# A change to a kernel

A Trainium2 kernel in Tile. Each change is traced through the code before it is run; then its result is given, and at the end why.

## The inputs

From the reference program:

~~~python
D_MODEL = 1024
BATCH = 1
SEQ = 1024
DEPTH = 2
CHUNK = 64
N_MIXERS = 2
FOX_HEADS = 8
FOX_HEAD_DIM = D_MODEL // FOX_HEADS
Q_BLOCK = 128
RET_HEADS = 4
RET_QK_DIM = D_MODEL // RET_HEADS
RET_V_DIM = 2 * D_MODEL // RET_HEADS
D_FF = -(-8 * D_MODEL // (3 * 256)) * 256
ROPE_BASE = 10000.0
EPS = 1e-6
N_FOX_LAYERS = (DEPTH + 1) // 2
N_RET_LAYERS = DEPTH // 2
kernel_name = "fox_retnet_interleaved_trunk"
_drawn_inputs = setup_inputs
def setup_inputs(seed: int = 0) -> dict:
    key = jax.random.key(seed)
    ks = jax.random.split(key, 12)
    f32 = jnp.float32
    x = jax.random.normal(ks[0], (BATCH, SEQ, D_MODEL), f32)
    norm_mix = 1.0 + 0.02 * jax.random.normal(ks[1], (DEPTH, D_MODEL), f32)
    norm_ffn = 1.0 + 0.02 * jax.random.normal(ks[2], (DEPTH, D_MODEL), f32)
    fox_w_in = jax.random.normal(ks[3], (N_FOX_LAYERS, D_MODEL, 3 * D_MODEL + FOX_HEADS), f32) * D_MODEL ** -0.5
    fox_b_f = 3.0 + 0.5 * jax.random.normal(ks[4], (N_FOX_LAYERS, FOX_HEADS), f32)
    fox_w_out = jax.random.normal(ks[5], (N_FOX_LAYERS, D_MODEL, D_MODEL), f32) * D_MODEL ** -0.5
    ret_w_in = jax.random.normal(ks[6], (N_RET_LAYERS, D_MODEL, 6 * D_MODEL), f32) * D_MODEL ** -0.5
    ret_w_out = jax.random.normal(ks[7], (N_RET_LAYERS, 2 * D_MODEL, D_MODEL), f32) * (2 * D_MODEL) ** -0.5
    ffn_w_in = jax.random.normal(ks[8], (DEPTH, D_MODEL, 2 * D_FF), f32) * D_MODEL ** -0.5
    ffn_w_out = jax.random.normal(ks[9], (DEPTH, D_FF, D_MODEL), f32) * D_FF ** -0.5
    final_norm = 1.0 + 0.02 * jax.random.normal(ks[10], (D_MODEL,), f32)
    return {"x": x, "norm_mix": norm_mix, "norm_ffn": norm_ffn,
            "fox_w_in": fox_w_in, "fox_b_f": fox_b_f, "fox_w_out": fox_w_out,
            "ret_w_in": ret_w_in, "ret_w_out": ret_w_out,
            "ffn_w_in": ffn_w_in, "ffn_w_out": ffn_w_out, "final_norm": final_norm}
def setup_inputs(seed=0):
    import zlib
    import numpy as np
    out = dict(_drawn_inputs(seed))
    spreads = {}
    factors = {}
    for name, (base, spread) in spreads.items():
        noise = np.random.default_rng([zlib.crc32(name.encode()), seed]).standard_normal(out[name].shape)
        drawn = base * np.exp(spread * noise) if base else spread * noise
        out[name] = __import__('jax').numpy.asarray(drawn.astype(out[name].dtype))
    for name, factor in factors.items():
        out[name] = (out[name] * factor).astype(out[name].dtype)
    return out
~~~

## The kernel

This version passes the check below. Parts that the changes do not touch are left out, as marked.

~~~python
from contextlib import ExitStack
import numpy as np
import concourse.bass as bass
import concourse.bass_isa as bass_isa
import concourse.tile as tile
from concourse import mybir
from concourse._compat import with_exitstack
F32 = mybir.dt.float32
F32R = mybir.dt.float32r
AF = mybir.ActivationFunctionType
ALU = mybir.AluOpType
PSUM = bass.MemoryType.PSUM
DRAM = bass.MemoryType.DRAM
P = 128
S = 1024
D = 1024
KT = D // P
H = 512
TB = S // P
EPS = 1e-6
FOX_HEADS = 8
RET_HEADS = 4
DFF = 2816
FT = DFF // P
CHUNK = 64
VF0 = 256 + FOX_HEADS
@with_exitstack
def trunk(ctx, tc, nc, d, out):
    cp = ctx.enter_context(tc.tile_pool(name="cp", bufs=1))
    yp = ctx.enter_context(tc.tile_pool(name="yp", bufs=16))
    dp = ctx.enter_context(tc.tile_pool(name="dp", bufs=1, space=DRAM))
    def const(name, shape):
        t = cp.tile(shape, F32, tag=name, name=name)
        nc.sync.dma_start(t, d[name])
        return t
    ones = cp.tile([P, P], F32, tag="ones", name="ones")
    nc.gpsimd.memset(ones, 1.0)
    zero = cp.tile([P, P], F32, tag="zero", name="zero")
    nc.scalar.activation(zero, ones, AF.Copy, scale=0.0)
    gains = cp.tile([P, 5, KT], F32, tag="gains", name="gains")
    nc.scalar.dma_start(gains, d["gains"])
    R = cp.tile([P, S], F32, tag="R", name="R")
    cnt = [0]
    def nm(s):
        cnt[0] += 1
        return f"{s}_{cnt[0]}"
    def small(shape, tag, bufs=2):
        return cp.tile(shape, F32, tag=tag, name=nm(tag), bufs=bufs)
    def wload(src, width=512):
        st = wp.tile([P, 512 + 16], F32, tag="st", name=nm("st"), bufs=2)[:, :width]
        nc.sync.dma_start(st, src)
        hi = wp.tile([P, 512 + 16], F32R, tag="wh", name=nm("wh"))[:, :width]
        lo = wp.tile([P, 512 + 16], F32R, tag="wl", name=nm("wl"))[:, :width]
        nc.scalar.copy(hi, st)
        nc.vector.tensor_tensor(lo, st, hi.bitcast(F32), op=ALU.subtract)
        return hi, lo
    def wtile(src, nk):
        parts = []
        for k in range(0, nk, 4):
            n = min(4, nk - k)
            hi, lo = wload(src[:, k * P:(k + n) * P], n * P)
            parts += [(hi[:, j * P:(j + 1) * P], lo[:, j * P:(j + 1) * P]) for j in range(n)]
        return parts
    def split(hi, lo, src):
        nc.scalar.copy(hi, src)
        nc.vector.tensor_tensor(lo, src, hi.bitcast(F32), op=ALU.subtract)
    def xtile():
        return (ap_.tile([P, S], F32R, tag="xh", name=nm("xh")),
                ap_.tile([P, S], F32R, tag="xl", name=nm("xl")))
    def mm3(ps, wts, acts, cols, first=True, last=True):
        n = len(wts)
        for k in range(n):
            wh, wl = wts[k]
            xh, xl = acts[k]
            nc.tensor.matmul(ps, wh, xh[:, cols], start=(first and k == 0), stop=False)
            nc.tensor.matmul(ps, wh, xl[:, cols], start=False, stop=False)
            nc.tensor.matmul(ps, wl, xh[:, cols], start=False, stop=(last and k == n - 1))
    HALF = (slice(0, H), slice(H, S))
    class Norm:
        def __init__(self, gi, pool, tag, acc_tag, bufs=2):
            self.gi, self.pool, self.tag, self.bufs = gi, pool, tag, bufs
            self.acc = [pool.tile([P, H], F32, tag=acc_tag, name=nm("acc"), bufs=2) for _ in range(2)]
            self.xg = []
            self.n = [0, 0]
        def feed(self, kt, halves, hi_lo=True):
            if hi_lo:
                g = gains[:, self.gi, kt:kt + 1]
                hi, lo = xtile()
                for h in range(2):
                    nc.scalar.activation(hi[:, HALF[h]], halves[h], AF.Copy, scale=g)
                    nc.vector.scalar_tensor_tensor(lo[:, HALF[h]], halves[h], g, hi[:, HALF[h]].bitcast(F32),
                                                   op0=ALU.mult, op1=ALU.subtract)
                self.xg.append((hi, lo))
        def square(self, h, src):
            if self.n[h] == 0:
                nc.scalar.activation(self.acc[h], src, AF.Square)
            else:
                q = self.pool.tile([P, H], F32, tag=self.tag, name=nm("sq"), bufs=self.bufs)
                nc.scalar.activation(q, src, AF.Square)
                nc.vector.tensor_tensor(self.acc[h], self.acc[h], q, op=ALU.add)
            self.n[h] += 1
    def rsqrt(v, n, r2=None):
        sd = small([P, n], "rs_a")
        nc.scalar.activation(sd, v, AF.Sqrt)
        r = small([P, n], "rs_b")
        nc.vector.reciprocal(r, sd)
        t = small([P, n], "rs_c")
        nc.vector.tensor_tensor(t, r, r, op=ALU.mult)
        nc.vector.tensor_tensor(t, t, v, op=ALU.mult)
        nc.vector.tensor_scalar(t, t, -0.5, 1.5, op0=ALU.mult, op1=ALU.add)
        if r2 is None:
            r2 = small([P, n], "rs_d")
        nc.vector.tensor_tensor(r2, r, t, op=ALU.mult)
        return r2
    def colsum(acc, mp, mtag):
        ps = mp.tile([P, H], F32, tag=mtag, name=nm("cs"))
        for b in range(4):
            nc.tensor.matmul(ps[:, b:b + 1], acc[:, b * P:(b + 1) * P], ones[:, 0:1], start=True, stop=True)
        return ps
    def rows(col, mp, mtag):
        ps = mp.tile([P, H], F32, tag=mtag, name=nm("rw"))
        for b in range(4):
            nc.tensor.matmul(ps[:, b * P:(b + 1) * P], col[:, b:b + 1].to_broadcast([P, P]), ident,
                             start=True, stop=True)
        return ps
    def rms(norm, mp, mtag, halves=(0, 1)):
        rc = small([P, TB], "rcol", 2)
        for h in halves:
            ps = colsum(norm.acc[h], mp, mtag)
            v = small([P, 4], "rv")
            nc.vector.tensor_scalar(v, ps[:, 0:4], 1.0 / D, EPS, op0=ALU.mult, op1=ALU.add)
            rsqrt(v, 4, rc[:, 4 * h:4 * h + 4])
        for h in halves:
            ps = rows(rc[:, 4 * h:4 * h + 4], mp, mtag)
            nc.scalar.copy(R[:, HALF[h]], ps)
        return rc
    xd = [dp.tile([P, S], F32, tag=f"xd{k}", name=f"xd{k}") for k in range(KT)]
    xd2 = [dp.tile([P, S], F32, tag=f"xe{k}", name=f"xe{k}") for k in range(KT)]
    with ExitStack() as fs:
        fp = fs.enter_context(tc.tile_pool(name="fox", bufs=2, reuse_waits="tile"))
        ap_ = fs.enter_context(tc.tile_pool(name="xg", bufs=KT, reuse_waits="tile"))
        wp = fs.enter_context(tc.tile_pool(name="wp", bufs=5, reuse_waits="tile"))
        mp = fs.enter_context(tc.tile_pool(name="foxp", bufs=1, space=PSUM, reuse_waits="tile"))
        od = [[dp.tile([P, S], F32, tag=f"od{h}{s}", name=f"od{h}{s}") for s in "hl"] for h in range(FOX_HEADS)]
        def mm_ps():
            return mp.tile([P, H], F32, tag="mm", name=nm("mm"), bufs=3)
        def half(tag, bufs=2):
            if tag in ("t", "x"):
                return yp.tile([P, H], F32, tag="y", name=nm(tag))
            return fp.tile([P, H], F32, tag=tag, name=nm(tag), bufs={"rec": 1, "o": 1}.get(tag, bufs))
        norm = Norm(0, fp, "acc", "mx")
        wk0 = None
        x0 = []
        for kt in range(KT):
            xs = []
            for h in range(2):
                t = half("t", 9)
                nc.sync.dma_start(t, d["xT"][:, kt, HALF[h]])
                xs.append(t)
            norm.feed(kt, xs)
            x0.append(xs)
            if kt == 0:
                wk0 = wtile(d["fox_qk"][1], KT)
        xg = norm.xg
        def proj_head(idx, evac):
            w = wk0 if idx == 1 else wtile(d["fox_qk"][idx], KT)
            for h in range(2):
                ps = mm_ps()
                mm3(ps, w, xg, HALF[h])
                evac(h, ps)
        def k_head(h):
            kh = fp.tile([P, S], F32R, tag="kh", name=nm("kh"))
            kl = fp.tile([P, S], F32R, tag="kl", name=nm("kl"))
            proj_head(2 * h + 1, lambda b, ps: split(kh[:, HALF[b]], kl[:, HALF[b]], ps))
            return kh, kl
        def q_head(h):
            qh = fp.tile([P, S], F32R, tag="qh", name=nm("qh"))
            ql = fp.tile([P, S], F32R, tag="ql", name=nm("ql"))
            def evac(b, ps):
                t = half("qf")
                nc.vector.tensor_tensor(t, ps, R[:, HALF[b]], op=ALU.mult)
                split(qh[:, HALF[b]], ql[:, HALF[b]], t)
            proj_head(2 * h, evac)
            return qh, ql
        def v_pair(p, rc):
            ws = []
            wid = VF0 if p == 0 else 256
            src = d["fox_v0"] if p == 0 else d["fox_v"][p - 1]
            for k in range(0, KT, 2):
                hi, lo = wload(src[:, k * wid:(k + 2) * wid], 2 * wid)
                ws += [(hi[:, j * wid:(j + 1) * wid], lo[:, j * wid:(j + 1) * wid]) for j in range(2)]
            vs = []
            z = small([P, TB, FOX_HEADS], "fz", 1) if p == 0 else None
            for b in range(TB):
                ps = mm_ps()
                tk = slice(b * P, (b + 1) * P)
                for k in range(KT):
                    xh, xl = xg[k]
                    wh, wl = ws[k]
                    nc.tensor.matmul(ps[:, :wid], xh[:, tk], wh, start=(k == 0), stop=False)
                    nc.tensor.matmul(ps[:, :wid], xh[:, tk], wl, start=False, stop=False)
                    nc.tensor.matmul(ps[:, :wid], xl[:, tk], wh, start=False, stop=(k == KT - 1))
                vh = fp.tile([P, 256], F32R, tag="vh", name=nm("vh"), bufs=12)
                vl = fp.tile([P, 256], F32R, tag="vl", name=nm("vl"), bufs=12)
                r = rc[:, b:b + 1]
                nc.scalar.activation(vh, ps[:, :256], AF.Copy, scale=r)
                nc.vector.scalar_tensor_tensor(vl, ps[:, :256], r, vh.bitcast(F32), op0=ALU.mult, op1=ALU.subtract)
                if p == 0:
                    nc.vector.scalar_tensor_tensor(z[:, b, :], ps[:, 256:VF0], r, bf, op0=ALU.mult, op1=ALU.add)
                vs.append((vh, vl))
            return vs, z
        def decay_bias(z):
            n = TB * FOX_HEADS
            zz = z.rearrange("p b h -> p (b h)")
            m = small([P, n], "f_m", 1)
            sg = small([P, n], "f_sg", 1)
            s = small([P, n], "f_s", 1)
            s2 = small([P, n], "f_s2", 1)
            a = small([P, n], "f_a", 1)
            nc.vector.tensor_scalar(m, zz, -1.0, None, op0=ALU.mult)
            nc.vector.tensor_tensor(m, m, zz, op=ALU.min)
# ... lines 222 to 233 left out
            nc.vector.tensor_scalar(m, zz, 0.0, None, op0=ALU.min)
            lf = small([P, n], "f_lf", 1)
            nc.vector.scalar_tensor_tensor(lf, a, -2.0, m, op0=ALU.mult, op1=ALU.add)
            ps = mp.tile([P, H], F32, tag="ms", name=nm("c"))
            nc.tensor.matmul(ps[:, 0:n], tri, lf, start=True, stop=True)
            nc.tensor.matmul(ps[:, n:2 * n], ones, lf, start=True, stop=True)
            pre = small([P, TB + 1, FOX_HEADS], "f_pre", 1)
            nc.vector.memset(pre[:, 0, :], 0.0)
            for b in range(TB):
                nc.vector.tensor_tensor(pre[:, b + 1, :], pre[:, b, :],
                                        ps[:, n + b * FOX_HEADS:n + (b + 1) * FOX_HEADS], op=ALU.add)
            c = small([P, TB, FOX_HEADS], "f_c", 1)
            nc.vector.tensor_tensor(c, ps[:, 0:n].rearrange("p (b h) -> p b h", b=TB), pre[:, 0:TB, :], op=ALU.add)
            dk = []
            for qh in range(2):
                t = small([P, TB, FOX_HEADS], f"f_d{qh}", 1)
                for b in range(TB):
                    nc.vector.tensor_tensor(t[:, b, :], pre[:, 4 * qh + 2, :], c[:, b, :], op=ALU.subtract)
                dk.append(t)
            return dk
        last_o = []
        def attend(h, kk, qq, vs, dk, rks):
            kh, kl = kk
            qh_, ql_ = qq
            vc = slice((h % 2) * P, (h % 2 + 1) * P)
            for qb in range(2):
                nkb = 4 * qb + 4
                ts = []
                mx = half("mx")
                for kb in range(nkb):
                    dg = kb - 4 * qb
                    c0 = max(0, min(dg, 2)) * P
                    ps = mp.tile([P, H], F32, tag="st", name=nm("st"), bufs=2)
                    ks = slice(kb * P, (kb + 1) * P)
                    qs = slice(qb * H + c0, (qb + 1) * H)
                    nc.tensor.matmul(ps[:, c0:], kh[:, ks], qh_[:, qs], start=True, stop=False)
                    nc.tensor.matmul(ps[:, c0:], kh[:, ks], ql_[:, qs], start=False, stop=False)
                    nc.tensor.matmul(ps[:, c0:], kl[:, ks], qh_[:, qs], start=False, stop=True)
                    t = half("t", 9)
                    nc.scalar.activation(t[:, c0:], ps[:, c0:], AF.Identity, scale=rks[:, kb:kb + 1],
                                         bias=dk[qb][:, kb, h:h + 1])
                    if dg >= 0:
                        w = (dg + 1) * P - c0
                        nc.gpsimd.affine_select(t[:, c0:c0 + w], t[:, c0:c0 + w], pattern=[[1, w]],
                                                compare_op=ALU.is_ge, fill=-1e30, base=c0 - dg * P,
                                                channel_multiplier=-1)
                    if kb == 0:
                        if qb == 0:
                            nc.gpsimd.tensor_copy(mx, t)
                    elif kb == 1 and qb == 1:
                        nc.vector.tensor_tensor(mx, ts[0][0], t, op=ALU.max)
                    else:
                        nc.vector.tensor_tensor(mx[:, c0:], mx[:, c0:], t[:, c0:], op=ALU.max)
                    ts.append((t, c0))
                M = half("M")
                nc.gpsimd.partition_all_reduce(M, mx, channels=P, reduce_op=bass_isa.ReduceOp.max)
                pv = mp.tile([P, H], F32, tag="pv", name=nm("pv"), bufs=2)
                acc = half("acc")
                for kb, (t, c0) in enumerate(ts):
                    nc.vector.tensor_tensor(t[:, c0:], t[:, c0:], M[:, c0:], op=ALU.subtract)
                    nc.scalar.activation(t[:, c0:], t[:, c0:], AF.Exp)
                    ph = fp.tile([P, H], F32R, tag="ph", name=nm("ph"), bufs=3)
                    pl = fp.tile([P, H], F32R, tag="pl", name=nm("pl"), bufs=3)
                    split(ph[:, c0:], pl[:, c0:], t[:, c0:])
                    vh, vl = vs[kb]
                    nc.tensor.matmul(pv[:, c0:], vh[:, vc], ph[:, c0:], start=(kb == 0), stop=False)
                    nc.tensor.matmul(pv[:, c0:], vh[:, vc], pl[:, c0:], start=False, stop=False)
                    nc.tensor.matmul(pv[:, c0:], vl[:, vc], ph[:, c0:], start=False, stop=(kb == nkb - 1))
                    if kb == 0:
                        if qb == 0:
                            nc.gpsimd.tensor_copy(acc, t)
                    elif kb == 1 and qb == 1:
                        nc.vector.tensor_tensor(acc, ts[0][0], t, op=ALU.add)
                    else:
                        nc.vector.tensor_tensor(acc[:, c0:], acc[:, c0:], t[:, c0:], op=ALU.add)
                sm = half("M")
                nc.gpsimd.partition_all_reduce(sm, acc, channels=P, reduce_op=bass_isa.ReduceOp.add)
                rec = half("rec")
                nc.scalar.activation(rec, sm, AF.Ln)
                nc.scalar.activation(rec, rec, AF.Exp, scale=-1.0)
                nc.vector.tensor_tensor(sm, sm, rec, op=ALU.mult)
                nc.vector.scalar_tensor_tensor(rec, sm, 2.0, rec, op0=ALU.subtract, op1=ALU.mult)
# ... lines 316 to 322 left out
                oh = fp.tile([P, H], F32R, tag="ph", name=nm("oh"), bufs=3)
                ol = fp.tile([P, H], F32R, tag="pl", name=nm("ol"), bufs=3)
# ... lines 325 to 327 left out
        def reload(h):
            hi, lo = xtile()
            nc.sync.dma_start(hi.bitcast(F32), od[h][0])
            dma = nc.sync.dma_start(lo.bitcast(F32), od[h][1])
            reloads.append(dma.ins)
            return hi, lo
# ... lines 334 to 341 left out
        bf = cp.tile([P, FOX_HEADS], F32, tag="bf", name="bf")
# ... lines 343 to 357 left out
        norm = Norm(1, fp, "acc", "mx")
        xs = []
        for n in range(KT):
            w = wtile(d["fox_o"][n], KT)
            hv = []
            for b in range(2):
                tg, nb = (("mm", 3), ("mm", 3), ("mm", 3), ("st", 2), ("st", 2), ("pv", 2))[(2 * n + b) % 6]
                ps = mp.tile([P, H], F32, tag=tg, name=nm("op"), bufs=nb)
# ... lines 366 to 374 left out
    bp = ctx.enter_context(tc.tile_pool(name="big", bufs=56, reuse_waits="tile"))
    yq = ctx.enter_context(tc.tile_pool(name="yq", bufs=4, reuse_waits="tile"))
    sp = ctx.enter_context(tc.tile_pool(name="sp", bufs=6, reuse_waits="tile"))
    mp = ctx.enter_context(tc.tile_pool(name="mp", bufs=1, space=PSUM, reuse_waits="tile"))
    NB = 7
    def bu(s="b"):
        return bp.tile([P, H], F32R, tag="b", name=nm(s))
    def mm_ps():
        return mp.tile([P, H], F32, tag="mm", name=nm("mm"), bufs=NB)
    def qu(s):
        return yq.tile([P, H], F32, tag="q", name=nm(s))
    def bsplit(src, g=None):
        hi, lo = bu(), bu()
        if g is None:
            split(hi, lo, src)
        else:
            nc.scalar.activation(hi, src, AF.Copy, scale=g)
            nc.vector.scalar_tensor_tensor(lo, src, g, hi.bitcast(F32), op0=ALU.mult, op1=ALU.subtract)
        return hi, lo
    class Combos:
        NAMES = ("B11", "T2", "T1", "T3", "B21", "B22", "T4")
        def __init__(self, gi):
            self.gi = gi
            self.t = {n: [None] * 4 for n in self.NAMES}
            self.rest = []
        def feed(self, j, e, o, fresh=True):
            def gained(k, u):
                t = [qu("xg") if k == 0 else yu("xg") for _ in range(2)] if fresh else u
                for h in range(2):
                    nc.scalar.activation(t[h], u[h], AF.Copy, scale=gains[:, self.gi, k:k + 1])
                return t
            e, o = gained(2 * j, e), gained(2 * j + 1, o)
            t1 = sp.tile([P, H], F32, tag="sc", name=nm("t1"), bufs=4)
            t2 = sp.tile([P, H], F32, tag="sc", name=nm("t2"), bufs=4)
# ... lines 409 to 416 left out
        def finish(self):
            for n in self.NAMES[3:]:
                for j in range(4):
                    self.t[n][j] = bsplit(self.rest[j][n])
        def get(self, n):
            return self.t[n]
    class Stored:
        def __init__(self, name):
            self.d = {n: dp.tile([P, 4 * H], F32, tag=name + n, name=name + n) for n in Combos.NAMES}
            self.t = {}
        def put(self, j, e, o):
            t1, t2, t4 = qu("t1"), qu("t2"), qu("t4")
            nc.vector.tensor_tensor(t1, e[1], e[0], op=ALU.subtract)
            nc.vector.tensor_tensor(t2, o[1], t1, op=ALU.subtract)
            nc.vector.tensor_tensor(e[1], o[1], e[1], op=ALU.subtract)
            nc.vector.tensor_tensor(t4, o[0], t2, op=ALU.subtract)
            for n, t in zip(Combos.NAMES, (e[0], t2, t1, e[1], o[0], o[1], t4)):
                nc.sync.dma_start(self.d[n][:, j * H:(j + 1) * H], t)
        def get(self, n):
            if n not in self.t:
                self.t[n] = []
                for i in range(2):
                    st = sp.tile([P, 1024], F32, tag="st", name=nm("st"), bufs=5)
                    nc.sync.dma_start(st, self.d[n][:, i * 1024:(i + 1) * 1024])
                    self.t[n] += [bsplit(st[:, HALF[j]]) for j in range(2)]
            return self.t[n]
    def wsplit(src):
        hi = sp.tile([P, 512], F32R, tag="wh", name=nm("wh"))
        lo = sp.tile([P, 512], F32R, tag="wl", name=nm("wl"))
        split(hi, lo, src)
        return hi, lo
    class Blocks:
        def __init__(self, src):
            self.s1, self.ready = None, {}
            sts = []
            for i in range(2):
                st = sp.tile([P, 1024], F32, tag="st", name=nm("st"), bufs=5)
                nc.sync.dma_start(st, src[:, i * 1024:(i + 1) * 1024])
                sts.append(st)
            self.a11, self.a12 = sts[0][:, 0:512], sts[0][:, 512:1024]
            self.a21, self.a22 = sts[1][:, 0:512], sts[1][:, 512:1024]
        def sums(self, early=False):
            if early:
                self.s1, self.s2 = qu("s1"), qu("s2")
            else:
                self.s1 = sp.tile([P, 512], F32, tag="sc", name=nm("s1"), bufs=4)
                self.s2 = sp.tile([P, 512], F32, tag="sc", name=nm("s2"), bufs=4)
            nc.vector.tensor_tensor(self.s1, self.a21, self.a22, op=ALU.add)
            nc.vector.tensor_tensor(self.s2, self.s1, self.a11, op=ALU.subtract)
        def early(self):
            self.ready["A11"] = wsplit(self.a11)
            self.sums(True)
            self.ready["S2"] = wsplit(self.s2)
# ... lines 470 to 487 left out
    PRODUCTS = (("A11", "B11", "a"), ("S2", "T2", "b"), ("S1", "T1", "c"), ("S3", "T3", "b"),
                ("A12", "B21", "a"), ("S4", "B22", "c"), ("A22", "T4", "b"))
    def yu(s):
        return yp.tile([P, H], F32, tag="y", name=nm(s))
    class Products:
        def __init__(self, src, X):
            self.w, self.X, self.banks = src if isinstance(src, Blocks) else Blocks(src), X, {}
        def __call__(self, i):
            n, t, bk = PRODUCTS[i]
# ... lines 497 to 504 left out
            for j in range(4):
                js = slice(j * P, (j + 1) * P)
                th, tl = tt[j]
                f = new and j == 0
                nc.tensor.matmul(ps, hi[:, js], th, start=f, stop=False, skip_group_check=not new)
                nc.tensor.matmul(ps, hi[:, js], tl, start=False, stop=False, skip_group_check=not new)
                nc.tensor.matmul(ps, lo[:, js], th, start=False, stop=(j == 3), skip_group_check=not new)
    def pair_acc(src, X, y, first):
        prod = Products(src, X)
        banks = prod.banks
        if first:
            y.update({n: yu(n) for n in ("11", "12", "21", "22")}, p=qu("p"))
        def add(n, bk):
            nc.vector.tensor_tensor(y[n], banks[bk], y[n], op=ALU.add)
        def put(n, bk):
            nc.scalar.copy(y[n], banks[bk]) if first else add(n, bk)
        prod(0)
        put("p", "a")
# ... lines 523 to 534 left out
    def paired_out(wsrc, stored, scale_rows, xold):
        ys = [{} for _ in range(4)]
        out = [[None, None] for _ in range(KT)]
        for g, X in enumerate(stored):
            for n in range(4):
# ... lines 540 to 545 left out
                for i in range(2):
                    for h in range(2):
# ... lines 548 to 550 left out
                        xo = sp.tile([P, H], F32, tag="xo", name=nm("xo"), bufs=2)
# ... lines 552 to 555 left out
    def pair_T(src, X):
        prod = Products(src, X)
        banks = prod.banks
        prod(0)
        p1 = yu("p1")
        nc.scalar.copy(p1, banks["a"])
        prod(1)
        u2 = yu("u2")
        nc.vector.tensor_tensor(u2, banks["b"], p1, op=ALU.add)
        prod(2)
        prod(3)
        u3 = yu("u3")
        nc.vector.tensor_tensor(u3, banks["b"], p1, op=ALU.add)
        c22 = yu("c22")
        nc.vector.tensor_tensor(c22, banks["c"], u3, op=ALU.add)
        prod(4)
# ... lines 572 to 576 left out
    def pair_N(srcs, X):
        ws = [Blocks(s) for s in srcs]
        banks = {}
        def prod(n, t, bk):
            parts = [w.get(n) for w in ws]
            new = bk not in banks
            if new:
                banks[bk] = [mm_ps(), mm_ps()]
            for s in range(2):
                ps = banks[bk][s]
                for b in range(2):
                    o = ps[:, b * 256:(b + 1) * 256]
                    tk = slice((2 * s + b) * P, (2 * s + b + 1) * P)
                    for j in range(4):
                        hi, lo = parts[j // 2]
                        js = slice(j % 2 * 256, (j % 2 + 1) * 256)
                        th, tl = X.get(t)[j]
                        f = new and j == 0 and b == 0
# ... lines 595 to 598 left out
        prod(*PRODUCTS[0])
        p1 = [yu("p1"), yu("p1")]
        for s in range(2):
            nc.scalar.copy(p1[s], banks["a"][s])
        for w in ws:
            w.sums()
        prod(*PRODUCTS[1])
        u2, u3, c22 = [[yu(x), yu(x)] for x in ("u2", "u3", "c22")]
        for s in range(2):
            nc.vector.tensor_tensor(u2[s], banks["b"][s], p1[s], op=ALU.add)
        prod(*PRODUCTS[2])
        prod(*PRODUCTS[3])
        for s in range(2):
            nc.vector.tensor_tensor(u3[s], banks["b"][s], p1[s], op=ALU.add)
            nc.vector.tensor_tensor(c22[s], banks["c"][s], u3[s], op=ALU.add)
        prod(*PRODUCTS[4])
        prod(*PRODUCTS[5])
        for s in range(2):
            nc.vector.tensor_tensor(u2[s], banks["c"][s], u2[s], op=ALU.add)
        prod(*PRODUCTS[6])
        for s in range(2):
            nc.vector.tensor_tensor(p1[s], banks["b"][s], p1[s], op=ALU.add)
            nc.scalar.copy(u3[s], banks["a"][s])
        return u3, u2, p1, c22
    def wtile2(src, nk):
        parts = []
        for k in range(0, nk, 4):
            n = min(4, nk - k)
            st = sp.tile([P, 1024], F32, tag="st", name=nm("st"), bufs=5)
            nc.sync.dma_start(st[:, :n * P], src[:, k * P:(k + n) * P])
            hi = sp.tile([P, 512], F32R, tag="wh", name=nm("wh"))
            lo = sp.tile([P, 512], F32R, tag="wl", name=nm("wl"))
            split(hi[:, :n * P], lo[:, :n * P], st[:, :n * P])
            parts += [(hi[:, j * P:(j + 1) * P], lo[:, j * P:(j + 1) * P]) for j in range(n)]
        return parts
    def mm_u(ps, wts, acts, h):
        n = len(wts)
        for k in range(n):
            wh, wl = wts[k]
            xh, xl = acts[k][h]
            nc.tensor.matmul(ps, wh, xh, start=(k == 0), stop=False)
            nc.tensor.matmul(ps, wh, xl, start=False, stop=False)
            nc.tensor.matmul(ps, wl, xh, start=False, stop=(k == n - 1))
    def load_units(src, gate=None):
        r = []
        st = sp.tile([P, 1024], F32, tag="st", name=nm("st"), bufs=5)
        nc.sync.dma_start(st, src)
        if gate is not None:
            gt = sp.tile([P, 1024], F32, tag="st", name=nm("st"), bufs=5)
            nc.sync.dma_start(gt, gate)
            nc.vector.tensor_tensor(st, st, gt, op=ALU.mult)
        for h in range(2):
            r.append(bsplit(st[:, HALF[h]]))
        return r
    def out_proj(wsrc, y, acts, xnew, gi, nextw):
        norm = Norm(gi, sp, "sc", "sacc", 4)
        X = Combos(gi)
        for n in range(KT):
            if n == KT - 2:
                nw = Blocks(nextw)
                nw.early()
            w = wtile2(wsrc[n, :, -len(acts) * P:], len(acts))
            for h in range(2):
                ps = mm_ps()
                mm_u(ps, w, acts, h)
                u = y[n][h]
                nc.vector.tensor_tensor(u, ps, u, op=ALU.add)
                norm.square(h, u)
                nc.sync.dma_start(xnew[n][:, HALF[h]], u)
            if n % 2:
                X.feed(n // 2, y[n - 1], y[n])
        X.finish()
        return X, norm, nw
    def ffn(i, X, nrm, xold, xnew, last, nw):
        ad = [dp.tile([P, S], F32, tag=f"ad{i}_{f}", name=f"ad{i}_{f}") for f in range(16, FT)]
        stored = [Stored(f"ac{i}_{g}_") for g in range(2)]
        for f in range(FT):
            c11, c12, c21, c22, t = pair_T(nw if f == 0 and nw else d["ffn_in"][i, f], X)
            if f == 0:
                rms(nrm, mp, "ms")
            nc.vector.tensor_tensor(t, c11, R[:, HALF[0]], op=ALU.mult)
            nc.scalar.activation(t, t, AF.Silu)
            nc.vector.tensor_tensor(c12, c12, R[:, HALF[1]], op=ALU.mult)
            nc.scalar.activation(c12, c12, AF.Silu)
            nc.vector.tensor_tensor(c21, c21, t, op=ALU.mult)
            nc.vector.tensor_tensor(c22, c22, c12, op=ALU.mult)
            if f < 16:
                if f % 2 == 0:
                    even = (c21, c22)
                else:
                    stored[f // 8].put(f % 8 // 2, even, (c21, c22))
                continue
            nc.vector.tensor_tensor(c21, c21, R[:, HALF[0]], op=ALU.mult)
            nc.vector.tensor_tensor(c22, c22, R[:, HALF[1]], op=ALU.mult)
            nc.sync.dma_start(ad[f - 16][:, HALF[0]], c21)
            nc.sync.dma_start(ad[f - 16][:, HALF[1]], c22)
        y = paired_out(d["ffn_out_pairs"][i], stored, True, xold)
        wsrc = d["ffn_out"][i]
        acts = [load_units(t) for t in ad]
        if not last:
            return out_proj(wsrc, y, acts, xnew, 2, d["ret_qk"][1])
        norm = Norm(4, sp, "sc", "sacc", 4)
        ws = []
        for n in range(KT):
            w = []
            for k in (0, 4):
                wid = min(4, len(ad) - k) * P
                st = sp.tile([P, 1024], F32, tag="st", name=nm("st"), bufs=5)[:, :wid]
                nc.sync.dma_start(st, wsrc[n, :, k * P:k * P + wid])
                hi, lo = bu()[:, :wid], bu()[:, :wid]
                split(hi, lo, st)
                w += [(hi[:, j * P:(j + 1) * P], lo[:, j * P:(j + 1) * P]) for j in range(wid // P)]
            ws.append(w)
        for h in range(2):
            for n in range(KT):
                u = y[n][h]
                ps = mm_ps()
                mm_u(ps, ws[n], acts, h)
                nc.vector.tensor_tensor(u, ps, u, op=ALU.add)
                norm.square(h, u)
            rms(norm, mp, "ms", (h,))
            for n in range(KT):
                u = y[n][h]
                nc.vector.scalar_tensor_tensor(u, u, gains[:, 4, n:n + 1], R[:, HALF[h]],
                                               op0=ALU.mult, op1=ALU.mult)
                nc.sync.dma_start(out[:, n, HALF[h]], u)
        return None
    X = Combos(1)
    for j in range(4):
        X.feed(j, xs[2 * j], xs[2 * j + 1], False)
    X.finish()
    X, nrm, nw = ffn(0, X, norm, xd, xd2, False, None)
    qd = [[dp.tile([P, S], F32, tag=f"qd{k}", name=f"qd{k}") for k in range(2 * h, 2 * h + 2)] for h in range(RET_HEADS)]
    kd = [[dp.tile([P, S], F32, tag=f"kd{k}", name=f"kd{k}") for k in range(2 * h, 2 * h + 2)] for h in range(RET_HEADS)]
    vd = [dp.tile([P, 2 * D], F32, tag=f"vd{k}", name=f"vd{k}") for k in range(TB)]
    gd = [dp.tile([P, S], F32, tag=f"gd{k}", name=f"gd{k}") for k in range(16)]
    zd = [dp.tile([P, S], F32, tag=f"zd{k}", name=f"zd{k}") for k in range(16)]
    gpn = const("ret_gpn", [P, 2, RET_HEADS, TB])
    cos, sin = [qu("cos") for _ in range(2)], [qu("sin") for _ in range(2)]
    for h in range(2):
        nc.sync.dma_start(cos[h], d["ret_cos"][:, HALF[h]])
        nc.sync.dma_start(sin[h], d["ret_sin"][:, HALF[h]])
    def rotated(src, dst):
        c11, c12, c21, c22, t = pair_T(src, X)
        for h, (t1, t2) in enumerate(((c11, c21), (c12, c22))):
            m1, m2 = yu("m1"), yu("m2")
            m3 = t if h == 0 else yu("m3")
            nc.vector.tensor_tensor(m1, t1, cos[h], op=ALU.mult)
            nc.vector.tensor_tensor(m2, t1, sin[h], op=ALU.mult)
            nc.vector.tensor_tensor(m3, t2, sin[h], op=ALU.mult)
            nc.vector.tensor_tensor(t2, t2, cos[h], op=ALU.mult)
            nc.gpsimd.tensor_tensor(m1, m1, m3, op=ALU.subtract)
            nc.gpsimd.tensor_tensor(m2, m2, t2, op=ALU.add)
            nc.sync.dma_start(dst[0][:, HALF[h]], m1)
            nc.sync.dma_start(dst[1][:, HALF[h]], m2)
    def values(h):
        cc = pair_N((d["ret_v"][2 * h], d["ret_v"][2 * h + 1]), X)
        for i, c in enumerate(cc):
            th, ch = i % 2, i // 2
            for s in range(2):
                for b in range(2):
                    col = h * 512 + ch * 256
                    nc.sync.dma_start(vd[4 * th + 2 * s + b][:, col:col + 256], c[s][:, b * 256:(b + 1) * 256])
    def gates(p):
        c11, c12, c21, c22, t = pair_T(d["ret_g"][p], X)
        if p == 0:
            rcs.append(rms(nrm, mp, "ms"))
        for k, h, c in ((0, 0, c11), (0, 1, c12), (1, 0, c21), (1, 1, c22)):
            o = t if c is c11 else c
            nc.vector.tensor_tensor(o, c, R[:, HALF[h]], op=ALU.mult)
            nc.scalar.activation(o, o, AF.Silu)
            nc.sync.dma_start(gd[2 * p + k][:, HALF[h]], o)
    rcs = []
    for h in range(RET_HEADS):
        rotated(nw if h == 0 else d["ret_qk"][1 + 2 * h], kd[h])
        gates(2 * h)
        rotated(d["ret_qk"][2 * h], qd[h])
        values(h)
        gates(2 * h + 1)
    rc = rcs[0]
    r2 = small([P, TB], "r2", 1)
    nc.vector.tensor_tensor(r2, rc, rc, op=ALU.mult)
    kap = small([P, RET_HEADS, TB], "kap", 1)
    rho = small([P, RET_HEADS, TB], "rho", 1)
    rho2 = small([P, RET_HEADS, TB], "rho2", 1)
    for h in range(RET_HEADS):
        nc.vector.tensor_tensor(kap[:, h, :], gpn[:, 0, h, :], r2, op=ALU.mult)
# ... lines 786 to 789 left out
    def load_v(h, b):
        st = sp.tile([P, 1024], F32, tag="st", name=nm("st"), bufs=5)[:, :512]
        nc.sync.dma_start(st, vd[b][:, h * 512:(h + 1) * 512])
        sm = small([P, 1], "vsum", 3)
        hi, lo = bu(), bu()
        nc.scalar.activation(hi, st, AF.Copy, accum_out=sm)
        m = small([P, 1], "vmean", 3)
        nc.vector.tensor_scalar(m, sm, -1.0 / 512, None, op0=ALU.mult)
        nc.scalar.activation(hi, st, AF.Identity, bias=m)
        nc.vector.scalar_tensor_tensor(lo, st, m, hi.bitcast(F32), op0=ALU.add, op1=ALU.subtract)
        return hi, lo
    def load_k(h):
        ks, kf = [], []
        for e in range(2):
            st = sp.tile([P, 1024], F32, tag="st", name=nm("st"), bufs=5)
            nc.sync.dma_start(st, kd[h][e])
            ks.append([bsplit(st[:, HALF[i]]) for i in range(2)])
            kf.append(st)
        kt = []
        for i in range(2):
            ps = mm_ps()
            for b in range(2):
                for e in range(2):
                    tk = slice((2 * i + b) * P, (2 * i + b + 1) * P)
                    c = (2 * b + e) * P
                    nc.tensor.matmul(ps[:, c:c + P], kf[e][:, tk], ident, start=True, stop=True)
            hi, lo = bu(), bu()
            for b in range(2):
                r = kap[:, h, 2 * i + b:2 * i + b + 1]
                c = slice(b * 256, (b + 1) * 256)
                nc.scalar.activation(hi[:, c], ps[:, c], AF.Copy, scale=r)
                nc.vector.scalar_tensor_tensor(lo[:, c], ps[:, c], r, hi[:, c].bitcast(F32),
                                               op0=ALU.mult, op1=ALU.subtract)
            kt += [(hi[:, b * 256:(b + 1) * 256], lo[:, b * 256:(b + 1) * 256]) for b in range(2)]
        return ks, kt
    def state(kt, vv):
        r = []
        for e in range(2):
            ps = mm_ps()
            es = slice(e * P, (e + 1) * P)
            for b in range(4):
                kh, kl = kt[b]
# ... lines 832 to 834 left out
                nc.tensor.matmul(ps, kl[:, es], vh, start=False, stop=(b == 3))
            r.append(bsplit(ps))
        return r
    heads = {}
    def prepare(h):
        kk, kt = load_k(h)
        qq = [load_units(qd[h][e]) for e in range(2)]
        vv = [load_v(h, b) for b in range(TB)]
        heads[h] = [kk, kt, qq, vv, None, []]
    def scores(h, ib, dg):
        kk, _, qq = heads[h][:3]
        jb = 4 * ib + dg
        c0 = min(dg, 2) * P
        ps = mm_ps()
        js = slice(dg * P, (dg + 1) * P)
        for e in range(2):
            kh, kl = kk[e][ib]
            qh, ql = qq[e][ib]
            nc.tensor.matmul(ps[:, c0:], kh[:, js], qh[:, c0:], start=(e == 0), stop=False)
            nc.tensor.matmul(ps[:, c0:], kh[:, js], ql[:, c0:], start=False, stop=False)
            nc.tensor.matmul(ps[:, c0:], kl[:, js], qh[:, c0:], start=False, stop=(e == 1))
        ah = sp.tile([P, H], F32R, tag="wh", name=nm("ah"))
        al = sp.tile([P, H], F32R, tag="wl", name=nm("al"))
        kc = kap[:, h, jb:jb + 1]
        if dg == 3:
            zs = slice(c0, c0 + P)
            nc.scalar.copy(ah[:, zs], zero)
            nc.vector.tensor_copy(al[:, zs], zero)
        ds_ = slice(dg * P, (dg + 1) * P)
        tmp = sp.tile([P, H], F32, tag="sc", name=nm("atd"), bufs=4)[:, :P]
        nc.vector.scalar_tensor_tensor(tmp, ps[:, ds_], kc, mask[:, h * P:(h + 1) * P], op0=ALU.mult, op1=ALU.mult)
        split(ah[:, ds_], al[:, ds_], tmp)
        c1 = (dg + 1) * P
        if c1 < H:
            nc.scalar.activation(ah[:, c1:], ps[:, c1:], AF.Copy, scale=kc)
            nc.vector.scalar_tensor_tensor(al[:, c1:], ps[:, c1:], kc, ah[:, c1:].bitcast(F32),
                                           op0=ALU.mult, op1=ALU.subtract)
        return ah, al
    def weighted(h, ib, dg, a, yps):
        ah, al = a
        vh, vl = heads[h][3][4 * ib + dg]
        c0 = min(dg, 2) * P
        for vt in range(4):
            vs = slice(vt * P, (vt + 1) * P)
            nc.tensor.matmul(yps[vt][:, c0:], vh[:, vs], ah[:, c0:], start=(ib == 0 and dg == 0), stop=False)
            nc.tensor.matmul(yps[vt][:, c0:], vh[:, vs], al[:, c0:], start=False, stop=False)
            nc.tensor.matmul(yps[vt][:, c0:], vl[:, vs], ah[:, c0:], start=False, stop=(dg == 3))
    def crossed(h, yps):
        qq, st_ = heads[h][2], heads[h][4]
        for vt in range(4):
            vs = slice(vt * P, (vt + 1) * P)
            for e in range(2):
                sh, sl = st_[e]
                qh, ql = qq[e][1]
                nc.tensor.matmul(yps[vt], sh[:, vs], qh, start=(e == 0), stop=False)
                nc.tensor.matmul(yps[vt], sh[:, vs], ql, start=False, stop=False)
                nc.tensor.matmul(yps[vt], sl[:, vs], qh, start=False, stop=False)
    def finish(h, ib, yps):
        acc = sp.tile([P, H], F32, tag="sacc", name=nm("yacc"), bufs=2)
        ys = []
        for vt in range(4):
            y = yu("yt")
            nc.scalar.copy(y, yps[vt])
            if vt == 0:
                nc.scalar.activation(acc, y, AF.Square)
            else:
                sq = yu("sq")
                nc.scalar.activation(sq, y, AF.Square)
                nc.vector.tensor_tensor(acc, acc, sq, op=ALU.add)
            ys.append(y)
        cs = colsum(acc, mp, "ms")
        var = small([P, 4], "yv")
        rs = slice(4 * ib, 4 * ib + 4)
        nc.vector.scalar_tensor_tensor(var, cs[:, 0:4], 1.0 / 512, rho2[:, h, rs], op0=ALU.mult, op1=ALU.mult)
        nc.vector.tensor_scalar(var, var, EPS, None, op0=ALU.add)
        r = rsqrt(var, 4)
        fac = small([P, 4], "yf")
        nc.vector.tensor_tensor(fac, r, rho[:, h, rs], op=ALU.mult)
        fb = rows(fac, mp, "ms")
        for vt in range(4):
            nc.vector.tensor_tensor(ys[vt], ys[vt], fb, op=ALU.mult)
            if h < 1:
                g = yu("g")
                nc.sync.dma_start(g, gd[4 * h + vt][:, HALF[ib]])
                nc.vector.tensor_tensor(ys[vt], ys[vt], g, op=ALU.mult)
# ... lines 920 to 942 left out
    acts = [load_units(*t) for t in zg[:8]]
    for n in range(KT):
        w = wtile2(d["ret_o"][n], 8)
        for h in range(2):
# ... lines 947 to 949 left out
            xo = sp.tile([P, H], F32, tag="xo", name=nm("xo"), bufs=2)
# ... lines 951 to 954 left out
def _cols(w, width):
    k, n = w.shape
    return np.ascontiguousarray(
        w.reshape(k // P, P, n // width, width).transpose(2, 1, 0, 3).reshape(n // width, P, (k // P) * width))
def _alt(w, i):
    k, n = w.shape
    return w.reshape(k, n // 256, 2, P)[:, :, i].reshape(k, n // 2)
def _quad(u, v, js):
    r = [w.reshape(KT // 2, 2, P, -1)[list(js)].transpose(2, 1, 0, 3).reshape(P, 2, -1) for w in (u, v)]
    return np.ascontiguousarray(np.concatenate(r, axis=1).reshape(P, -1))
def _pairs(u, v, width):
    n = u.shape[1] // width
    return np.stack([_quad(u[:, i * width:(i + 1) * width], v[:, i * width:(i + 1) * width], range(4)) for i in range(n)])
def _col_pairs(w):
    return _pairs(_alt(w, 0), _alt(w, 1), P)
# ... lines 970 to 989 left out
def kernel(**inputs):
# ... lines 991 to 993 left out
    arr = _constants()
    def cols(v):
        return v.reshape(-1, KT, P).transpose(2, 0, 1)
    arr["xT"] = np.ascontiguousarray(a["x"][0].T.reshape(KT, P, S).transpose(1, 0, 2))
# ... lines 998 to 1019 left out
    d = {k: nc.dram_tensor(k, v.shape, mybir.dt.from_np(v.dtype), kind="ExternalInput").ap() for k, v in arr.items()}
    out = nc.dram_tensor("outT", (P, KT, S), F32, kind="ExternalOutput").ap()
# ... lines 1022 to 1027 left out
~~~

## The check

Each version is built for the chip and then run in the instruction-level simulator with its race detector on. The run must end, and the outputs must be finite and agree with the reference within bounds. A version can fail by a data race, a semaphore race, a deadlock, NaN or inf, wrong values, a read of memory that it has not written, or a refusal by the build. The simulator fills memory that was never written with NaN and refuses most reads of bytes that still belong to an earlier tile. Tile gives a tile its slot at its first write; tiles of one tag take their slots in the order in which the code first writes them, while other ready work may be reordered; a deadlock over slots is found when the kernel is built.

## Change 1, to the kernel above

~~~diff
--- before.py
+++ after.py
@@ -91,13 +91,14 @@
                     nc.vector.scalar_tensor_tensor(lo[:, HALF[h]], halves[h], g, hi[:, HALF[h]].bitcast(F32),
                                                    op0=ALU.mult, op1=ALU.subtract)
                 self.xg.append((hi, lo))
-        def square(self, h, src):
-            if self.n[h] == 0:
-                nc.scalar.activation(self.acc[h], src, AF.Square)
+        def square(self, h, src, cols=slice(0, H), first=None):
+            acc = self.acc[h][:, cols]
+            if self.n[h] == 0 if first is None else first:
+                nc.scalar.activation(acc, src, AF.Square)
             else:
-                q = self.pool.tile([P, H], F32, tag=self.tag, name=nm("sq"), bufs=self.bufs)
+                q = self.pool.tile([P, H], F32, tag=self.tag, name=nm("sq"), bufs=self.bufs)[:, :cols.stop - cols.start]
                 nc.scalar.activation(q, src, AF.Square)
-                nc.vector.tensor_tensor(self.acc[h], self.acc[h], q, op=ALU.add)
+                nc.vector.tensor_tensor(acc, acc, q, op=ALU.add)
             self.n[h] += 1
     def rsqrt(v, n, r2=None):
         sd = small([P, n], "rs_a")
@@ -112,14 +113,14 @@
             r2 = small([P, n], "rs_d")
         nc.vector.tensor_tensor(r2, r, t, op=ALU.mult)
         return r2
-    def colsum(acc, mp, mtag):
+    def colsum(acc, mp, mtag, nb=4):
         ps = mp.tile([P, H], F32, tag=mtag, name=nm("cs"))
-        for b in range(4):
+        for b in range(nb):
             nc.tensor.matmul(ps[:, b:b + 1], acc[:, b * P:(b + 1) * P], ones[:, 0:1], start=True, stop=True)
         return ps
-    def rows(col, mp, mtag):
+    def rows(col, mp, mtag, nb=4):
         ps = mp.tile([P, H], F32, tag=mtag, name=nm("rw"))
-        for b in range(4):
+        for b in range(nb):
             nc.tensor.matmul(ps[:, b * P:(b + 1) * P], col[:, b:b + 1].to_broadcast([P, P]), ident,
                              start=True, stop=True)
         return ps
@@ -631,11 +632,11 @@
             split(hi[:, :n * P], lo[:, :n * P], st[:, :n * P])
             parts += [(hi[:, j * P:(j + 1) * P], lo[:, j * P:(j + 1) * P]) for j in range(n)]
         return parts
-    def mm_u(ps, wts, acts, h):
+    def mm_u(ps, wts, acts, h, cols=slice(0, H)):
         n = len(wts)
         for k in range(n):
             wh, wl = wts[k]
-            xh, xl = acts[k][h]
+            xh, xl = (t[:, cols] for t in acts[k][h])
             nc.tensor.matmul(ps, wh, xh, start=(k == 0), stop=False)
             nc.tensor.matmul(ps, wh, xl, start=False, stop=False)
             nc.tensor.matmul(ps, wl, xh, start=False, stop=(k == n - 1))
@@ -709,19 +710,26 @@
                 split(hi, lo, st)
                 w += [(hi[:, j * P:(j + 1) * P], lo[:, j * P:(j + 1) * P]) for j in range(wid // P)]
             ws.append(w)
-        for h in range(2):
+        for c0, c1 in ((0, 512), (512, 768), (768, 1024)):
+            h, wid = c0 // H, c1 - c0
+            cs = slice(c0 - h * H, c1 - h * H)
+            us = []
             for n in range(KT):
-                u = y[n][h]
+                u = y[n][h][:, cs]
                 ps = mm_ps()
-                mm_u(ps, ws[n], acts, h)
-                nc.vector.tensor_tensor(u, ps, u, op=ALU.add)
-                norm.square(h, u)
-            rms(norm, mp, "ms", (h,))
+                mm_u(ps[:, :wid], ws[n], acts, h, cs)
+                nc.vector.tensor_tensor(u, ps[:, :wid], u, op=ALU.add)
+                norm.square(h, u, cs, n == 0)
+                nc.scalar.activation(u, u, AF.Copy, scale=gains[:, 4, n:n + 1])
+                us.append(u)
+            nb = wid // P
+            ps = colsum(norm.acc[h][:, cs], mp, "ms", nb)
+            v = small([P, nb], "rv")
+            nc.vector.tensor_scalar(v, ps[:, 0:nb], 1.0 / D, EPS, op0=ALU.mult, op1=ALU.add)
+            ps = rows(rsqrt(v, nb), mp, "ms", nb)
             for n in range(KT):
-                u = y[n][h]
-                nc.vector.scalar_tensor_tensor(u, u, gains[:, 4, n:n + 1], R[:, HALF[h]],
-                                               op0=ALU.mult, op1=ALU.mult)
-                nc.sync.dma_start(out[:, n, HALF[h]], u)
+                nc.vector.tensor_tensor(us[n], us[n], ps[:, :wid], op=ALU.mult)
+                nc.sync.dma_start(out[:, n, c0:c1], us[n])
         return None
     X = Combos(1)
     for j in range(4):
~~~

### Trace

1. The hunks, in order:
   - `square` gains `cols` and `first`. It writes `self.acc[h][:, cols]`, and `q` is cut to the column count.
   - `colsum` and `rows` gain `nb=4` as their loop bound. The PSUM tag is unchanged.
   - `mm_u` gains `cols`, which slices `xh` and `xl`.
   - The last-layer tail of `ffn` loops over (0,512), (512,768) and (768,1024). It scales `u` by the gain on ScalarE, replaces `rms` by inline `colsum`, `rsqrt` and `rows`, multiplies by the PSUM row tile, and stores `out[:, n, c0:c1]`. Tags touched: `mm`, `ms`, `sc`, `sacc`, `rv`, `rs_a` to `rs_d`, `y`.

2. Old callers. `norm.square(h, u)` in `out_proj` now gets `cols=slice(0, H)` and `first=None`. The line `if self.n[h] == 0 if first is None else first:` parses as one conditional expression, so the test is again `self.n[h] == 0`. `acc` covers 512 columns and `q` is cut to 512. `colsum` and `rows` in `rms` and `finish` keep `nb` 4, and `mm_u(ps, w, acts, h)` slices 0:512. These calls behave as before.

3. Index arithmetic of the tail.
   - Trip 1: `h`=0, `wid`=512, `cs`=0:512, `nb`=4.
   - Trip 2: `h`=512//512=1, `wid`=256, `cs`=0:256, `nb`=2.
   - Trip 3: `h`=768//512=1, `wid`=256, `cs`=256:512, `nb`=2.

   The three ranges cover 0 to 1024 once, so every column of `out` is stored once for each `n`. All slices lie inside the 512-column tiles.

4. Matmuls. `ad` has FT-16=6 tiles, so `acts` has 6 entries of two halves, and each `ws[n]` has 4+2=6 weight pairs. For trip 3, n=0, `xh` is [128,256] starting at column 256, and the output is `ps[:, :256]`. Both widths are 256. Each group starts with `start=(k == 0)` on a fresh `mm` tile, clears its bank's bits and writes 256 columns. The Vector add reads exactly `ps[:, :wid]`, so columns 256 to 511 of the bank are never read. A 256-column moving operand at a 1024-byte offset is element aligned, and one PSUM bank holds the output.

5. Is `acc[1]` initialised for both halves? In trip 2, n=0 passes `first=True`, so ScalarE writes columns 0:256; n=1 to 7 add into them. In trip 3, n=0 again passes `first=True` and writes columns 256:512. Had the count decided, `n[1]` would be 8 by then and the add would read unwritten columns. The argument `n == 0` prevents that. Trip 2's `colsum` takes `norm.acc[1][:, 0:256]` with two blocks, so it does not reach the unwritten half.

6. Does scaling `u` in place disturb the norm? The order written is the Vector add into `u`, `square` reading `u`, then `nc.scalar.activation(u, u, AF.Copy, scale=gains[:, 4, n:n + 1])`. The sum of squares therefore uses the unscaled value. The scale waits for `square`'s read because Tile tracks write-after-read on the tile. The scale operand is [128,1], and `gains` was loaded at the start with five rows, so row 4 is in range. The final result is y * gain * rstd; the old one multiplied the same three factors in the same order.

7. The reduction. `colsum` writes columns 0 to `nb`-1 of an `ms` tile, and `tensor_scalar` reads `ps[:, 0:nb]`, exactly those. `v` is [P,nb]; `rsqrt(v, nb)` makes [P,nb] temporaries and, without `r2`, takes `rs_d` and returns it. These tags were used at width 4; tiles of one tag share slots sized to the largest, so a [P,2] tile fits. Block b of `v` holds the sum for columns c0+128b onward, one token per partition.

8. `rows` with `nb`=2 multiplies the broadcast column by `ident`, so out[m, j] = col[j] on every partition m. It writes columns 0:256, which equals `wid`=nb*128. With `nb`=4 it fills 512. The multiply reads `ps[:, :wid]`, so no unwritten PSUM is read. The definition of `ident` is in left-out lines, but `load_k` uses it before this point.

9. Is there a slot cycle on `ms`, which has one buffer under `mp`'s `bufs=1`? In trip 1 the `colsum` tile is read only by the `tensor_scalar` into `v`. The `rows` tile needs that slot and depends on `v` through `rsqrt`, whose last reader of the first tile is already done by then. The `rows` tile is released after eight multiplies. Trip 2's `colsum` needs the slot after them, and none of the multiplies waits on trip 2: their other operand, `us[n]`, is from trip 1. The chain runs one way. `mm` has 7 banks plus one for `ms`, eight in all, as before.

10. Engine legality of the new multiply: `us[n]` in SBUF, `ps` in PSUM, output in SBUF. The Trainium skill allows a VectorE instruction one tensor input from PSUM, and there is exactly one here. The old form read `R` from SBUF. A PE write against this read falls on one bank, but the reader waits for the last `rows` matmul, and the next writer waits for the slot release.

11. Could trip 3 collide with trip 2's stores? Both use tile `y[n][1]`: the DMA of trip 2 reads columns 0:256, and trip 3 writes 256:512. The bytes are disjoint, and Tile adds any wait needed. The DRAM destinations 512:768 and 768:1024 are disjoint too.

12. What depended on the removed `rms` call? It wrote `R` and returned `rc`. In the last `ffn`, `R` is read by the feed-forward products and by `paired_out` before this loop. The rewritten loop no longer reads `R`, and this branch ends in `return None`. No reader is left behind.

13. Storage. `q` still takes a full [P,512] tile before the cut, in `sc` with 4 buffers. `bu` demand stays 32 for weights (8x2x2) and 24 for `acts` (6x2x2), 56 in all against `bufs=56`. No `yu` tile is added beyond the 16 of `y`. `rs_d` rotates over two slots, each freed by its `rows` matmuls. SBUF growth is nil.

14. Weighing. Ordering, initialisation, shapes and slots all close on printed lines. The riskiest new access is the direct read of the single-buffered `ms` row tile by eight multiplies between two `colsum` tiles. It closes because `us[n]` belongs to the same trip and the multiplies need nothing later. The second riskiest, the first write of `acc[1][:, 256:512]`, closes on `norm.square(h, u, cs, n == 0)`. The expectation is a run that ends with values matching the reference up to rounding.

Verdict before the run: it passes the check (chance of passing: 93 in 100).

### Result

The version passed the check.

## Why change 1 passed

A near version deadlocked:

~~~text
DeadlockException: Deadlock detected!
Tile v_4818_23793 (needed by I-23794, InstActivation from kernel.py::724) is waiting for a slot of tag 'y' of pool 'yp' (bufs=16); all of that tag's slots are held by 11_4395_22186, 11_4491_22463, 11_4517_22600, 11_4543_22737, 12_4396_22187, 12_4492_22464, 12_4518_22601, 12_4544_22738, 21_4397_22188, 21_4493_22465, 21_4519_22602, 21_4545_22739, 22_4398_22189, 22_4494_22466, 22_4520_22603, 22_4546_22740.
Tile cs_4870_24206 (needed by I-24207, InstMatmult from kernel.py::119) is waiting for a slot of tag 'ms' of pool 'mp' (bufs=1); all of that tag's slots are held by rw_4846_23987.
[cut]
~~~

From that version to this one:

~~~diff
--- before.py
+++ after.py
@@ -721,7 +721,6 @@
                 nc.vector.tensor_tensor(u, ps[:, :wid], u, op=ALU.add)
                 norm.square(h, u, cs, n == 0)
-                v = yu("v")[:, :wid]
-                nc.scalar.activation(v, u, AF.Copy, scale=gains[:, 4, n:n + 1])
-                us.append(v)
+                nc.scalar.activation(u, u, AF.Copy, scale=gains[:, 4, n:n + 1])
+                us.append(u)
             nb = wid // P
             ps = colsum(norm.acc[h][:, cs], mp, "ms", nb)
~~~

The change could most easily have broken on the slots of tag `y`. `yp` has 16, and `paired_out` fills four dictionaries with `yu(n) for n in ("11", "12", "21", "22")`: 16 tiles, all still live when the last-layer loop begins. The line that keeps it right is `nc.scalar.activation(u, u, AF.Copy, scale=gains[:, 4, n:n + 1])`, with `us.append(u)`: the scaled value stays in the accumulator's own slot.

The near version wrote it into `v = yu("v")[:, :wid]`, a 17th tile. Its first write reads `u`, so the slot of that `u` cannot be released before the activation, and the activation cannot run without a slot. The other 15 are each released only after a later `v` write, which comes behind this one in the order of the tag. The message shows this: `v_4818_23793` waits for tag `y`, and four tiles each named `11`, `12`, `21` and `22` hold all 16. Counting names in code order makes `v_4818` the first trip at n = 0, `rw_4846` that trip's row tile and `cs_4870` the second trip's `colsum`. The `ms` wait is thus a consequence: `rw_4846` is freed only by multiplies that need the `v` tiles.

The rule, a tile takes its slot at its first write and keeps it until its readers and writers finish, comes from Tile and agrees with the message.

The trace in hindsight. The forecast was right. Step 13 decided it with "No yu tile is added beyond the 16 of `y`"; it gave the count but did not say that all 16 are live when the loop begins. Recounted: 32 + 24 = 56 `bu` tiles, 7 + 1 PSUM banks, 6 `acts` entries. Step 9's one-way chain on `ms` holds because `us[n]` is `u` and needs no new slot. Step 8 rested on `ident`, and step 12 partly on `paired_out`, whose lines are left out. The pass settles those doubts for the check; the chip is not run.

To carry over. When a loop gains a temporary from a pool tag, count the tiles of that tag still live at its first write. If they fill every slot and none of them can be released before that write, the temporary's own input among them, the build deadlocks, whereas writing in place needs no slot.
